# A change to a kernel

A Trainium2 kernel in raw Bass. Each change is traced through the code before it is run; then its result is given, and at the end why.

## The inputs

From the reference program:

~~~python
D_MODEL = 1024
BATCH = 1
SEQ = 512
DEPTH = 1
HEAD_DIM = 64
NSA_HEADS = 8
NSA_KV_GROUPS = 2
SWA_HEADS = 8
SWA_KV_GROUPS = 2
FOX_HEADS = 8
MIX_WIDTH = 8 * HEAD_DIM
N_BRANCH = 3
Q_BLOCK = 128
CMP_LEN = 32
CMP_STRIDE = 16
CMP_HIDDEN = 256
SLC_LEN = 64
SLC_TOPK = 8
NSA_WINDOW = 256
SWA_WINDOW = 128
N_BUCKETS = 32
MAX_DISTANCE = 128
D_FF = 256 * ((8 * D_MODEL // 3 + 255) // 256)
CONV_WIDTH = 3
RMS_EPS = 1e-6
NEG_INF = -1e30
FORCE_SCORE = 1e9
N_QK_GAINS = 6
KV_A = NSA_KV_GROUPS * HEAD_DIM
KV_B = SWA_KV_GROUPS * HEAD_DIM
IN_SPLITS = (
    ('a_q', NSA_HEADS * HEAD_DIM), ('a_kc', KV_A), ('a_vc', KV_A), ('a_ks', KV_A), ('a_vs', KV_A),
    ('a_kw', KV_A), ('a_vw', KV_A), ('a_gate', NSA_HEADS * 3),
    ('b_q', SWA_HEADS * HEAD_DIM), ('b_k', KV_B), ('b_v', KV_B),
    ('c_q', FOX_HEADS * HEAD_DIM), ('c_k', FOX_HEADS * HEAD_DIM), ('c_v', FOX_HEADS * HEAD_DIM),
    ('c_f', FOX_HEADS),
    ('merge', N_BRANCH * D_MODEL),
)
DEPTH_2 = 2
def setup_inputs(seed=0):
    out = dict(first_inputs(seed))
    for name, value in second_inputs(seed + 1).items():
        if name != "x":
            out[name + "_2"] = value
    return out
def setup_inputs(seed=0):
    import zlib
    import numpy as np
    out = dict(_drawn_inputs(seed))
    spreads = {}
    factors = {'qk_gain': 2.922,
     'sinks': 7.727,
     'conv_b': 3.78,
     'b_ada_2': 2.752,
     'q_scale_2': 8.0,
     'k_scale_2': 8.0,
     'sgu_ln_g_2': 25.069,
     'sgu_ln_b_2': 25.059,
     'b_spatial_2': 25.528,
     'w_branch_a_2': 3.224}
    for name, (base, spread) in spreads.items():
        noise = np.random.default_rng([zlib.crc32(name.encode()), seed]).standard_normal(out[name].shape)
        drawn = base * np.exp(spread * noise) if base else spread * noise
        out[name] = jnp.asarray(drawn.astype(out[name].dtype))
    for name, factor in factors.items():
        out[name] = (out[name] * factor).astype(out[name].dtype)
    return out
~~~

## The kernel

This version passes the check below. Parts that the changes do not touch are left out, as marked.

~~~python
from contextlib import ExitStack
import numpy as np
import concourse.bass as bass
from concourse import mybir
F32 = mybir.dt.float32
R32 = mybir.dt.float32r
ACT = mybir.ActivationFunctionType
ALU = mybir.AluOpType
AX = mybir.AxisListType
P = 128
T = 512
TT = T // P
D = 1024
DK = D // P
# ... lines 15 to 26 left out
def shape_constants():
    p = np.arange(P)[:, None]
    c = np.arange(P)[None, :]
    ident = np.eye(P, dtype=np.float32)
    block = ((p // HD) == (c // HD)).astype(np.float32)
# ... lines 32 to 63 left out
    before = (np.arange(P)[:, None] < np.arange(P)[None, :]).astype(np.float32)
# ... lines 65 to 77 left out
class Program:
    def __init__(self, nc, dram):
        self.nc, self.dram, self.previous, self.stages = nc, dram, None, 0
    def sb(self, ctx, name, shape, dtype=F32):
        return ctx.enter_context(self.nc.sbuf_tensor(f"{name}_{self.stages}", shape, dtype))
    def ps(self, ctx, name, shape):
        return ctx.enter_context(self.nc.psum_tensor(f"{name}_{self.stages}", shape, F32))
    def stage(self, *names, pool_dma=()):
        return Stage(self, names, pool_dma)
# ... lines 87 to 92 left out
        self.prog, self.names, self.pool_dma = prog, names + pool_dma, pool_dma
# ... lines 94 to 98 left out
        self.block = nc.Block()
        block = self.block.__enter__()
        before = self.prog.previous
        if before is not None and before.sems:
            @block.sync
            def _(sp):
                for name, sem in zip(before.names, before.sems):
                    if name not in before.pool_dma:
                        sp.sem_clear(sem)
        if before is not None and before.pool_dma:
            @block.gpsimd
            def _(pool):
                for name, sem in zip(before.names, before.sems):
                    if name in before.pool_dma:
                        pool.dma_reset(range(sem.num, sem.num + 1))
                        pool.sem_clear(sem)
# ... lines 115 to 121 left out
class Ring:
# ... lines 123 to 125 left out
        self.loaded = [ctx.enter_context(prog.nc.semaphore(f"weights_loaded_{i}")) for i in range(slots)]
        self.used = ctx.enter_context(prog.nc.semaphore("weights_used"))
        self.plan()
    def plan(self):
        chunks = self.chunks
        self.issued = 0
        total = [0] * self.slots
# ... lines 133 to 185 left out
        def _(act):
            for k in range(src.shape[1]):
                act.copy(hi[:, k, :], src[:, k, :]).then_inc(s["hi_ready"], 1)
        @block.vector
        def _(dve):
            for k in range(src.shape[1]):
                dve.wait_ge(s["hi_ready"], k + 1)
                dve.tensor_tensor(lo[:, k, :], src[:, k, :], hi[:, k, :].bitcast(F32), ALU.subtract)
def rows(w, k=DK):
    return w.rearrange("(k p) n -> p k n", p=P)
def vectors(prog, ring, dst, views):
    nc = prog.nc
    n = dst.shape[-1]
    with ExitStack() as ctx:
        lines = prog.sb(ctx, "lines", [n, P])
        bank = prog.ps(ctx, "lines_turned", [P, P])
        with prog.stage("loaded", "turned") as (block, s):
            @block.sync
            def _(sp):
                for at, count, cols, view in views:
                    sp.dma_start(lines[at:at + count, cols], view).then_inc(s["loaded"], 16)
                if ring:
                    ring.run_ahead(sp, 0)
            @block.tensor
            def _(pe):
                pe.wait_ge(s["loaded"], 16 * len(views))
                pe.transpose(bank[:, 0:n], lines[:, :], prog.ident[0:n, 0:n]).then_inc(s["turned"], 1)
            @block.vector
            def _(dve):
                dve.wait_ge(s["turned"], 1)
                dve.tensor_copy(dst, bank[:, 0:n])
def as_rows(view):
    return view.rearrange("(k p) -> k p", p=P)
ALL, LEFT, RIGHT = slice(0, P), slice(0, HD), slice(HD, P)
def norm_model(prog, src, gain, dst):
    nc = prog.nc
    with ExitStack() as ctx:
# ... lines 223 to 225 left out
        total = prog.ps(ctx, "total", [P, T])
        with prog.stage("squared", "summed", "total_ready", "root_ready", "rstd_ready") as (block, s):
            @block.scalar
            def _(act):
                for k in range(DK):
                    if k >= 2:
                        act.wait_ge(s["summed"], k - 1)
                    act.activation(sq[:, k % 2, :], src[:, k, :], ACT.Square).then_inc(s["squared"], 1)
                act.wait_ge(s["summed"], DK)
                act.activation(root[:, :], total[:, :], ACT.Sqrt, bias=prog.eps[:, 0:1],
                               scale=1.0 / D).then_inc(s["root_ready"], 1)
            @block.tensor
            def _(pe):
                for k in range(DK):
                    pe.wait_ge(s["squared"], k + 1)
                    pe.matmul(total[:, :], prog.ones[:, :], sq[:, k % 2, :], start=(k == 0),
                              stop=(k == DK - 1)).then_inc(s["summed"], 1)
            @block.vector
            def _(dve):
                dve.wait_ge(s["root_ready"], 1)
                dve.reciprocal(rstd[:, :], root[:, :]).then_inc(s["rstd_ready"], 1)
                dve.wait_ge(s["rstd_ready"], 1)
                for k in range(DK):
                    dve.scalar_tensor_tensor(out=dst[:, k, :], in0=src[:, k, :], scalar=gain[:, k:k + 1],
                                             in1=rstd[:, :], op0=ALU.mult, op1=ALU.mult)
def norm_heads(prog, tiles):
    nc = prog.nc
    with ExitStack() as ctx:
# ... lines 254 to 256 left out
        total = prog.ps(ctx, "total", [P, 2, T])
        with prog.stage("squared", "summed", "root_ready", "rstd_ready", "normed") as (block, s):
            @block.scalar
            def _(act):
                def roots(i):
                    n = tiles[i][0].shape[-1]
                    act.wait_ge(s["summed"], i + 1)
# ... lines 264 to 267 left out
                for i, (x, g) in enumerate(tiles):
                    if i >= 2:
                        act.wait_ge(s["summed"], i - 1)
# ... lines 271 to 275 left out
            def _(pe):
                for i, (x, g) in enumerate(tiles):
# ... lines 278 to 281 left out
                    pe.matmul(total[:, i % 2, 0:n], prog.block_ones[:, :], sq[:, i % 2, 0:n], start=True,
                              stop=True).then_inc(s["summed"], 1)
# ... lines 284 to 294 left out
def transpose_tiles(prog, jobs, pieces=1):
    nc = prog.nc
    with ExitStack() as ctx:
        banks = prog.ps(ctx, "turned", [P, 4, T])
# ... lines 299 to 301 left out
        with prog.stage("turned", "emptied_dve", "emptied_act") as (block, s):
            @block.tensor
            def _(pe):
                for j, (sources, dst) in enumerate(jobs):
                    if j >= 4:
                        pe.wait_ge(s["emptied_dve"] if j % 2 == 0 else s["emptied_act"], (j - 4) // 2 + 1)
                    for i, src in enumerate(sources):
                        last = pe.transpose(banks[:, j % 4, i * P:(i + 1) * P], src, prog.ident[:, :])
                    last.then_inc(s["turned"], 1)
            @block.vector
            def _(dve):
                for j in range(0, len(jobs), 2):
                    dve.wait_ge(s["turned"], j + 1)
                    dve.tensor_copy(jobs[j][1], bank(j)).then_inc(s["emptied_dve"], 1)
            @block.scalar
            def _(act):
                for j in range(1, len(jobs), 2):
                    act.wait_ge(s["turned"], j + 1)
                    act.copy(jobs[j][1], bank(j)).then_inc(s["emptied_act"], 1)
def project(prog, ring, tiles, h, first, end):
    nc = prog.nc
    h_hi, h_lo = h
    with ExitStack() as ctx:
        banks = prog.ps(ctx, "products", [P, 4, T])
# ... lines 326 to 332 left out
            def _(sp):
                ring.run_ahead(sp, end)
            @block.tensor
            def _(pe):
                for j in range(len(tiles)):
                    bank = banks[:, j % 4, :]
                    if j >= 4:
                        pe.wait_ge(s["emptied_dve"] if j % 2 == 0 else s["emptied_act"], (j - 4) // 2 + 1)
                    split.product(pe, s, 2 * j, bank, h_hi, h_lo, 0, True, False)
                    split.product(pe, s, 2 * j + 1, bank, h_hi, h_lo, 4, False, True)
# ... lines 343 to 370 left out
def attention(prog, units, beside=None):
    nc = prog.nc
    with ExitStack() as ctx:
        scores = prog.ps(ctx, "scores", [P, 3, T])
        turned = prog.ps(ctx, "turned", [P, 2, T])
        summed = prog.ps(ctx, "summed", [P, 2, T])
# ... lines 377 to 382 left out
        with prog.stage("scores_ready", "logits_ready", "probs_ready", "turned_ready", "probsT_ready",
                        "summed_ready", "out_ready", "dve_step", "pool_step", "folded", "ada_step") as (block, s):
            last_unit = len(units) - 1
            if beside:
                ring, c0, cond, acc = beside
                @block.sync
                def _(sp):
                    ring.run_ahead(sp, c0 + ADA - ADA_FIRST)
                @block.gpsimd
                def _(pool):
                    step = Chain(s["pool_step"], pool)
                    for i in range(ADA - ADA_FIRST):
                        fold_rows(pool, ring, c0 + i, cond, acc[:, i, :], step).then_inc(s["folded"], 1)
# ... lines 396 to 436 left out
            def _(act):
# ... lines 438 to 447 left out
                def copy_turned(u):
# ... lines 449 to 453 left out
                    act.copy(probT[0:r, u % 2, 0:P * len(vs)],
                             turned[0:r, u % 2, 0:P * len(vs)]).then_inc(s["probsT_ready"], 1)
# ... lines 456 to 483 left out
                        link(dve.tensor_tensor(b, a, x["factor"], ALU.mult))
# ... lines 485 to 511 left out
def unit(q, k, n, v, out, bias=None, extra=None, sink=None, minus_sink=None, factor=None, adds=False):
    return dict(q=q, k=k, n=n, v=v, out=out, bias=bias, extra=extra, sink=sink, minus_sink=minus_sink,
                factor=factor, adds=adds)
# ... lines 515 to 519 left out
        def _(pool):
            for h in range(H):
                pool.memset(padded[half(1 - side_of(h)), h, :], 0.0)
        @block.vector
        def _(dve):
            for h in range(0, H, 2):
                dve.tensor_copy(padded[half(side_of(h)), h, :], qT[half(h), h // 2, :])
        @block.scalar
        def _(act):
            for h in range(1, H, 2):
                act.copy(padded[half(side_of(h)), h, :], qT[half(h), h // 2, :])
# ... lines 531 to 583 left out
                def _(sp):
                    for t in range(TT):
                        sp.dma_start(x_tok[:, t, :], d["x"][0, t * P:(t + 1) * P, :]).then_inc(s["loaded"], 16)
                    sp.wait_ge(s["loaded"], 16 * TT)
# ... lines 588 to 594 left out
                def _(dve):
                    for g in (0, 2, 4):
                        dve.tensor_scalar(gains[:, g:g + 1], gains[:, g:g + 1], HD ** -0.5, None, ALU.mult)
# ... lines 598 to 616 left out
            def _(sp):
                ring.clear(sp)
# ... lines 619 to 640 left out
            def _(dve):
                dve.memset(tab[32:33, :], MASKED).then_inc(s["filled"], 1)
                dve.wait_ge(s["filled"], 1)
                dve.wait_ge(s["loaded"], 32)
                for h in range(H):
                    last = dve.tensor_copy(tab_wide[:, h, :], tab[:, h:h + 1].to_broadcast([33, P]))
                last.then_inc(s["wide"], 1)
            @block.tensor
            def _(pe):
                pe.wait_ge(s["wide"], 1)
                for h in range(H):
                    if h >= 2:
                        pe.wait_ge(s["line_ready"], h - 1)
                    pe.matmul(spread[:, h % 2, 0:L_TAB], tab_wide[:, h, :], hot[:, :], start=True,
                              stop=True).then_inc(s["spread_ready"], 1)
# ... lines 656 to 683 left out
def mixer_a(prog, ring, at, h, oT, gains):
    nc, d = prog.nc, prog.dram
    with ExitStack() as ctx:
# ... lines 687 to 713 left out
            def _(act):
                act.activation(w_tok[:, :, P:P + 3 * H], w_tok[:, :, P:P + 3 * H], ACT.Sigmoid)
# ... lines 716 to 718 left out
            def _(dve):
                for h in range(H):
                    g = w_tok[:, 0, P + 3 * h:P + 3 * h + 1]
                    dve.tensor_scalar(factors[:, h:h + 1], g, prog.seen, None, ALU.mult)
# ... lines 723 to 747 left out
        for h in range(H):
            g = h // 4
            for t in range(TT):
# ... lines 751 to 754 left out
                factor = factors[:, h:h + 1] if t == 0 else w_tok[:, t, P + 3 * h:P + 3 * h + 1]
# ... lines 756 to 761 left out
def compress(prog, ring, at, cT, kcT, vc):
    nc, d = prog.nc, prog.dram
    with ExitStack() as ctx:
# ... lines 765 to 768 left out
        banks = prog.ps(ctx, "hidden", [P, 4, T])
# ... lines 770 to 775 left out
            def _(sp):
                for which in range(2):
                    sp.dma_start(w2[:, which, :, :], rows(d["cmp_w2"][0, which], 2)).then_inc(s["loaded"], 16)
                ring.run_ahead(sp, at["cmp_w1"] + 2)
# ... lines 780 to 821 left out
            def _(act):
                for j in range(4):
                    act.wait_ge(s["hidden_ready"], j + 1)
                    act.activation(hid[:, j // 2, j % 2, :], banks[:, j, 0:2 * N_CMP],
                                   ACT.Gelu_apprx_tanh).then_inc(s["gelu_ready"], 1)
# ... lines 827 to 838 left out
            def _(sp):
                sp.dma_start(sinks[:, 0, :], d["sinks"].to_broadcast([P, H])).then_inc(s["loaded"], 16)
            @block.vector
            def _(dve):
                dve.wait_ge(s["loaded"], 16)
                dve.tensor_scalar(sinks[:, 1, :], sinks[:, 0, :], -1.0, None, ALU.mult)
# ... lines 845 to 891 left out
                def _(sp):
                    sp.dma_start(fb[:, :], d["forget_bias"].rearrange("a h -> h a")).then_inc(s["loaded"], 16)
                @block.scalar
                def _(act):
                    link = Chain(s["step"], act)
                    act.wait_ge(s["loaded"], 16)
                    link(act.activation(work[:, 0, :], f[:, :], ACT.Identity, bias=fb[:, 0:1]))
                    link(act.activation(work[:, 1, :], work[:, 0, :], ACT.Abs))
                    link(act.activation(work[:, 1, :], work[:, 1, :], ACT.Exp, scale=-1.0))
                    act.activation(work[:, 1, :], work[:, 1, :], ACT.Ln, bias=1.0).then_inc(s["logs_ready"], 1)
                @block.gpsimd
                def _(pool):
                    pool.memset(right[:, :, :], 0.0).then_inc(s["ones_ready"], 1)
                    pool.memset(left[:, :], 0.0).then_inc(s["ones_ready"], 1)
# ... lines 906 to 936 left out
def merge_branches(prog, ring, c0, h, oT, y, n_branch):
# ... lines 938 to 941 left out
    with ExitStack() as ctx:
# ... lines 943 to 952 left out
        with prog.stage(*Split.SEMS, "branch_made", "gate_ready", "part_ready", "added", "y_rounded") as (block, s):
            @block.sync
            def _(sp):
                ring.run_ahead(sp, c0 + DK)
# ... lines 957 to 996 left out
            def _(dve):
                def weigh(i):
                    m, b = i // n_branch, i % n_branch
                    total = whole[:, m % 2, :]
# ... lines 1001 to 1006 left out
                    dve.tensor_tensor(dst, branch_ps[:, i % 2, :], gate[:, i % 2, :], ALU.mult).then_inc(s["added"], 1)
                    dve.wait_ge(s["added"], i - m)
                    if b >= 1:
                        dve.wait_ge(s["part_ready"], i)
                    dve.tensor_tensor(total, total, dst, ALU.add).then_inc(s["part_ready"], 1)
# ... lines 1012 to 1023 left out
def residual_product(prog, ring, c0, y, xT, factor=None):
    nc = prog.nc
    with ExitStack() as ctx:
        banks = prog.ps(ctx, "banks", [P, 4, T])
# ... lines 1028 to 1032 left out
        with prog.stage(*Split.SEMS, "added") as (block, s):
            @block.sync
            def _(sp):
                ring.run_ahead(sp, c0 + 2)
            @block.tensor
            def _(pe):
                for m in range(DK):
                    if m >= 4:
                        pe.wait_ge(s["added"], m - 3)
                    for half in range(2):
                        split.product(pe, s, 2 * m + half, banks[:, m % 4, :], *y, 4 * half, half == 0, half == 1)
            @block.scalar
            def _(act):
                for i in range(2 * DK):
                    split.round(act, s, i)
            @block.vector
            def _(dve):
                def add(m):
                    dve.wait_ge(s["piece_used"], 2 * m + 2)
                    scale = 1.0 if factor is None else factor[:, m:m + 1]
                    dve.scalar_tensor_tensor(out=xT[:, m, :], in0=banks[:, m % 4, :], scalar=scale, in1=xT[:, m, :],
                                             op0=ALU.mult, op1=ALU.add).then_inc(s["added"], 1)
# ... lines 1055 to 1060 left out
def conv_ffn(prog, ring, at, hT, xT, conv_w, conv_b):
    nc = prog.nc
    with ExitStack() as ctx:
# ... lines 1064 to 1078 left out
            def _(sp):
                ring.run_ahead(sp, c0 + FT // 2)
# ... lines 1081 to 1137 left out
        banks = prog.ps(ctx, "down", [P, 4, T])
        c1 = at["w_down"]
        with prog.stage("made", "added") as (block, s):
            @block.sync
            def _(sp):
                ring.run_ahead(sp, c1 + DK)
            @block.tensor
            def _(pe):
                for m in range(DK):
                    ring.wait(pe, c1 + m)
                    w = ring.slot(c1 + m, FT, P)
                    if m >= 4:
                        pe.wait_ge(s["added"], m - 3)
# ... lines 1151 to 1157 left out
            def _(dve):
                for m in range(DK):
                    dve.wait_ge(s["made"], m + 1)
                    dve.tensor_tensor(xT[:, m, :], banks[:, m % 4, :], xT[:, m, :], ALU.add).then_inc(s["added"], 1)
# ... lines 1162 to 1166 left out
EXPERTS, TOP, GROUPS, TOP_GROUPS = 64, 8, 8, 4
# ... lines 1168 to 1173 left out
ADA, ADA_FIRST = 12, 4
SHIFT1, SCALE1, GATE1, SHIFT2, SCALE2, GATE2 = [i * DK for i in range(6)]
# ... lines 1176 to 1249 left out
        last = pe.matmul(bank[:, j:j + 1], acc[:, j * P:(j + 1) * P], prog.ones[:, 0:1], start=True, stop=True)
    return last
def modulation(prog, ring, c0, bias, cond, mod):
    n = ADA_FIRST * 4
    with ExitStack() as ctx:
        acc = prog.sb(ctx, "ada_acc", [P, ADA_FIRST, 512])
        bank = prog.ps(ctx, "mod_ps", [P, n])
        with prog.stage("ada_ready", "made", "step") as (block, s):
            @block.sync
            def _(sp):
                ring.run_ahead(sp, c0 + ADA_FIRST)
            @block.tensor
            def _(pe):
                for i in range(ADA_FIRST):
                    pe.wait_ge(s["ada_ready"], i + 1)
                    sum_columns(prog, pe, acc[:, i, :], bank[:, 4 * i:4 * i + 4]).then_inc(s["made"], 1)
# ... lines 1266 to 1274 left out
def modulate(prog, xT, hT, mod, scale, shift):
    with prog.stage("read") as (block, s):
        @block.vector
        def _(dve):
            for k in range(DK):
                dve.tensor_scalar(hT[:, k, :], xT[:, k, :], mod[:, scale + k:scale + k + 1],
                                  mod[:, shift + k:shift + k + 1], ALU.mult, ALU.add).then_inc(s["read"], 1)
        @block.scalar
        def _(act):
            for k in range(DK):
                act.wait_ge(s["read"], k + 1)
                act.mul(xT[:, k, :], xT[:, k, :], ALPHA)
def layer_norm(prog, xT, gain, shift, experts=None):
    nc = prog.nc
    with ExitStack() as ctx:
# ... lines 1290 to 1293 left out
        total = prog.ps(ctx, "total", [P, 2, T])
        with prog.stage("total_ready", "mean_ready", "centred", "squared", "summed", "root_ready",
# ... lines 1296 to 1298 left out
                def _(sp):
                    experts.load_shared(sp)
            @block.tensor
            def _(pe):
# ... lines 1303 to 1305 left out
                for k in range(DK):
                    pe.wait_ge(s["squared"], k + 1)
                    pe.matmul(total[:, 1, :], prog.ones[:, :], sq[:, k % 2, :], start=(k == 0),
                              stop=(k == DK - 1)).then_inc(s["summed"], 1)
            @block.scalar
            def _(act):
                for k in range(DK):
                    act.wait_ge(s["centred"], k + 1)
                    if k >= 2:
                        act.wait_ge(s["summed"], k - 1)
                    act.activation(sq[:, k % 2, :], xT[:, k, :], ACT.Square).then_inc(s["squared"], 1)
                act.wait_ge(s["summed"], DK)
                act.activation(root[:, :], total[:, 1, :], ACT.Sqrt, bias=prog.ln_eps[:, 0:1],
                               scale=1.0 / D).then_inc(s["root_ready"], 1)
# ... lines 1320 to 1323 left out
            def _(dve):
                dve.wait_ge(s["total_ready"], 1)
                dve.tensor_scalar(mean[:, :], total[:, 0, :], 1.0 / D, None, ALU.mult).then_inc(s["mean_ready"], 1)
                dve.wait_ge(s["mean_ready"], 1)
                for k in range(DK):
                    dve.tensor_tensor(xT[:, k, :], xT[:, k, :], mean[:, :], ALU.subtract).then_inc(s["centred"], 1)
# ... lines 1330 to 1335 left out
def rotate(prog, tiles):
    nc, d = prog.nc, prog.dram
    with ExitStack() as ctx:
        turned = prog.sb(ctx, "rotated", [P, 2, T])
        banks = prog.ps(ctx, "swapped", [P, 2, T])
        cos, sin, swap = prog.cos, prog.sin, prog.swap
        with prog.stage("swapped", "sin_ready", "cos_ready", "done") as (block, s):
            @block.tensor
            def _(pe):
                for i, x in enumerate(tiles):
                    if i >= 2:
                        pe.wait_ge(s["sin_ready"], i - 1)
                    pe.matmul(banks[:, i % 2, :], swap, x, start=True, stop=True).then_inc(s["swapped"], 1)
            @block.vector
            def _(dve):
                for i, x in enumerate(tiles):
                    dve.wait_ge(s["swapped"], i + 1)
                    dve.tensor_tensor(turned[:, i % 2, :], banks[:, i % 2, :], sin, ALU.mult).then_inc(s["sin_ready"], 1)
# ... lines 1354 to 1356 left out
                    dve.tensor_tensor(x, x, turned[:, i % 2, :], ALU.add).then_inc(s["done"], 1)
# ... lines 1358 to 1383 left out
def spatial_gating(prog, ring, at, l, h, oT, acc, bias, mod):
    nc, d = prog.nc, prog.dram
    with ExitStack() as ctx:
# ... lines 1387 to 1405 left out
        banks = prog.ps(ctx, "mixed", [P, 2, T])
        with prog.stage("loaded", "mod_made", "gelu_v", "step", "moments_ready", "root_ready") as (block, s):
            @block.tensor
            def _(pe):
                sum_columns(prog, pe, acc[:, :, :].rearrange("p i n -> p (i n)"), mod_ps).then_inc(s["mod_made"], 1)
            @block.sync
            def _(sp):
                sp.dma_start(w_s[:, :, :], d["w_spatial_2"][l].rearrange("g i j -> i g j")).then_inc(s["loaded"], 16)
                sp.dma_start(b_s[:, :], d["b_spatial_2"][l]).then_inc(s["loaded"], 16)
                sp.dma_start(pairs[:, :], d["cst_pairs"]).then_inc(s["loaded"], 16)
                sp.dma_start(affine[:, 0, :], d["sgu_ln_g_2"][bass.ds(l, 1), :].to_broadcast([P, SGU])).then_inc(s["loaded"], 16)
                sp.dma_start(affine[:, 1, :], d["sgu_ln_b_2"][bass.ds(l, 1), :].to_broadcast([P, SGU])).then_inc(s["loaded"], 16)
                sp.wait_ge(s["loaded"], 80)
# ... lines 1419 to 1483 left out
        bank = prog.ps(ctx, "router_ps", [P, TT, EXPERTS])
# ... lines 1485 to 1490 left out
            def _(sp):
                sp.dma_start(d["tokens"].rearrange("(t p) n -> p t n", p=P), h_tok[:, :, :]).then_inc(s["stored"], 16)
                sp.wait_ge(s["stored"], 16)
# ... lines 1494 to 1509 left out
            def _(act):
                act.wait_ge(s["made"], 1)
                act.activation(score[:, :, :], bank[:, :, :], ACT.Sigmoid).then_inc(s["scored"], 1)
                for m in range(2):
                    act.wait_ge(s["gate_made"], m + 1)
                    act.activation(silu[:, m, :], gate_ps[:, m, :], ACT.Silu).then_inc(s["silu_ready"], 1)
# ... lines 1516 to 1559 left out
def make_lists(prog, experts, hid, acc, weight, sel, seat, info, plan, base):
    nc, d = prog.nc, prog.dram
    with ExitStack() as ctx:
        before, index, token = prog.before, prog.index, prog.token
# ... lines 1564 to 1573 left out
        cols = prog.sb(ctx, "cols", [P, 20])
# ... lines 1575 to 1581 left out
        with prog.stage("counted", "cols_ready", "turned", "step", "down_made", "copied") as (block, s):
            @block.tensor
            def _(pe):
# ... lines 1585 to 1592 left out
                for j in range(2 * TT):
                    t, side = j // 2, j % 2
# ... lines 1595 to 1603 left out
                last.then_inc(s["turned"], 1)
            @block.scalar
            def _(act):
                for j in range(2 * TT):
                    t, side = j // 2, j % 2
                    act.wait_ge(s["down_made"], j + 1)
                    act.copy(acc[:, t, side * 512:(side + 1) * 512], down_ps[:, j % 4, :]).then_inc(s["copied"], 1)
            @block.vector
            def _(dve):
# ... lines 1613 to 1645 left out
                def whole_unit(x, expert, seat_at):
                    scalar(more[:, :], wholes_to[:, :], x, ALU.is_le)
                    link(dve.tensor_reduce(expert, more[:, :], AX.X, ALU.add))
                    tensors(more[:, :], more[:, :], wholes_to[:, :], ALU.mult)
                    link(dve.tensor_reduce(col_of["from"], more[:, :], AX.X, ALU.max))
                    tensors(seat_at, x, col_of["from"], ALU.subtract)
                    scalar(seat_at, seat_at, float(P), ALU.mult)
                def odd_unit(x, expert, seat_at):
                    scalar(more[:, :], odd_to[:, :], x, ALU.is_le)
                    link(dve.tensor_reduce(expert, more[:, :], AX.X, ALU.add))
# ... lines 1656 to 1658 left out
                    link(dve.tensor_reduce(seat_at, fewer[:, :], AX.X, ALU.add))
# ... lines 1660 to 1690 left out
                dve.wait_ge(s["turned"], 1)
# ... lines 1692 to 1697 left out
                for t in range(TT):
                    link(dve.tensor_tensor_scan(turn[:, t, :], one, sel[:, t, :], 0.0, ALU.mult, ALU.add))
                    link(dve.tensor_tensor(turn[:, t, :], turn[:, t, :], sel[:, t, :], ALU.subtract))
                    link(dve.tensor_scalar(col[:, 2:3], token[:, t:t + 1], float(TOP), -float(ABSENT), ALU.mult, ALU.add))
# ... lines 1702 to 1705 left out
def routed_experts(prog, experts, seat, info, plan, base):
    nc, d = prog.nc, prog.dram
    with ExitStack() as ctx:
# ... lines 1709 to 1712 left out
        x = prog.sb(ctx, "x_seats", [P, 2, D])
        xT = prog.sb(ctx, "x_turned", [P, 2, DK, P])
# ... lines 1715 to 1717 left out
        y = prog.sb(ctx, "y_seats", [P, 2, D])
# ... lines 1719 to 1724 left out
        with prog.stage("matched", "found", "noted", "read_noted", "turned", "copied_dve", "copied_act",
# ... lines 1726 to 1771 left out
            def _(pool):
                def gather(r, b):
# ... lines 1774 to 1776 left out
                    if past(j, 2):
                        pool.wait_ge(s["turned"], j - 1)
# ... lines 1779 to 1782 left out
                def scatter(r, b):
# ... lines 1784 to 1789 left out
                    pool.indirect_dma_start(d["results"],
# ... lines 1791 to 1794 left out
                last_token, last_row = pool.to_reg(T - 1), pool.to_reg(TOP * T - 1)
# ... lines 1796 to 1813 left out
            def _(pe):
# ... lines 1815 to 1825 left out
                def turn(r, b):
# ... lines 1827 to 1831 left out
                    for k in range(DK):
                        last = pe.transpose(turn_ps[:, k // 4, (k % 4) * P:(k % 4 + 1) * P], x[:, b, k * P:(k + 1) * P],
                                            prog.ident[:, :])
                    last.then_inc(s["turned"], 1)
                def up(r, b):
# ... lines 1837 to 1843 left out
                    for k in range(DK):
                        for i, part in enumerate((ALL,) if b == 0 else halves):
                            made = pe.matmul(up_ps[part, b, :].rearrange("p (h n) -> p h n", h=2), xT[:, b, k, part],
# ... lines 1847 to 1849 left out
                def turn_hidden(r, b):
# ... lines 1851 to 1854 left out
                    for k in range(2):
                        last = pe.transpose(hid_ps[:, k * P:(k + 1) * P], hid[:, b, k * P:(k + 1) * P], prog.ident[:, :])
                    last.then_inc(s["hid_turned"], 1)
                def down(r, b):
# ... lines 1859 to 1862 left out
                    for side in range(2):
                        if past(j, 1):
                            pe.wait_ge(s["y_dve"] if side == 0 else s["y_act"], j)
                        for k in range(2):
                            for i, part in enumerate((ALL,) if b == 0 else halves):
                                made = pe.matmul(y_ps[part, side, :], hidT[:, b, k * P + part.start:k * P + part.stop],
                                                 experts.down(b + i)[:, k, side * 512:(side + 1) * 512],
# ... lines 1870 to 1901 left out
            def _(act):
                def copy(r, b):
                    j = 2 * r + b
                    act.wait_ge(s["turned"], j + 1)
                    if past(r, 1):
                        all_waited(act, up_made[b], r)
                    act.copy(xT[:, b, 4:8, :].rearrange("p k n -> p (k n)"), turn_ps[:, 1, :]).then_inc(s["copied_act"], 1)
# ... lines 1909 to 1951 left out
            def _(dve):
                def match(r, b):
# ... lines 1954 to 1957 left out
                    for t in range(TT):
                        for i, e in enumerate(es):
                            part = ALL if b == 0 else halves[i]
                            at = base[:, b, bass.ds((b + 1) * r + i, 1)]
                            last = dve.tensor_scalar(seats[:, b, t, part], prog.count[:, 0:part.stop - part.start], at,
                                                     seat[:, t, bass.ds(e, 1)], ALU.add, ALU.is_equal)
                    last.then_inc(s["matched"], 1)
                def keep(r, b):
# ... lines 1966 to 1969 left out
                    for i, part in enumerate((ALL,) if b == 0 else halves):
                        last = dve.tensor_scalar(read_at[part, b:b + 1], find_ps[part, 4 * i:4 * i + 1], float(ABSENT),
                                                 None, ALU.add)
                    last.then_inc(s["read_noted"], 1)
                    for i, part in enumerate((ALL,) if b == 0 else halves):
                        last = dve.tensor_copy(note[part, bass.ds(j, 1), :].rearrange("p a n -> p (a n)"),
                                               find_ps[part, 4 * i:4 * i + 3])
                    last.then_inc(s["noted"], 1)
                def copy(r, b):
                    j = 2 * r + b
                    dve.wait_ge(s["turned"], j + 1)
                    if past(r, 1):
                        all_waited(dve, up_made[b], r)
                    dve.tensor_copy(xT[:, b, 0:4, :].rearrange("p k n -> p (k n)"),
# ... lines 1984 to 2019 left out
                match(2, 1)
                def both(r):
                    keep(r + 1, 0)
                    product(r, 0)
                    weigh(r - 1, 1)
                    copy(r, 1)
                    match(r + 2, 0)
                    keep(r + 1, 1)
                    product(r, 1)
                    weigh(r, 0)
                    copy(r + 1, 0)
                    match(r + 2, 1)
                both(1)
# ... lines 2033 to 2084 stand in the diff
        small = prog.sb(ctx, "small_2", [P, 11 * DK + 2])
        mod = prog.sb(ctx, "mod", [P, 6 * DK])
        b_ada, cond = small[:, 0:6 * DK], small[:, 6 * DK:7 * DK]
        norms = small[:, 7 * DK:11 * DK].rearrange("p (i k) -> p i k", i=4)
        qk = small[:, 11 * DK:11 * DK + 2]
        rope = prog.sb(ctx, "rope", [P, 2 * T + P])
        router = prog.sb(ctx, "router", [P, DK * EXPERTS])
        rb = prog.sb(ctx, "router_bias", [P, EXPERTS])
        prog.cos, prog.sin, prog.swap = rope[:, 0:T], rope[:, T:2 * T], rope[:, 2 * T:2 * T + P]
        rw = router[:, :].rearrange("p (k n) -> p k n", k=DK)
        lists = prog.sb(ctx, "lists", [P, P + (TT + 1) * P + 1 + TT])
        prog.before = lists[:, 0:P]
        prog.count = lists[:, P:P + (TT + 1) * P]
        prog.index = lists[:, P + (TT + 1) * P:P + (TT + 1) * P + 1]
        prog.token = lists[:, P + (TT + 1) * P + 1:P + (TT + 1) * P + 1 + TT]
        with prog.stage("loaded") as (block, s):
            @block.sync
            def _(sp):
                sp.dma_start(lists[:, :], d["cst_lists"]).then_inc(s["loaded"], 16)
                sp.dma_start(rope[:, :], d["cst_rope"]).then_inc(s["loaded"], 16)
                sp.wait_ge(s["loaded"], 32)
        prog.finish()
        with nc.Fori(0, LAYERS) as l:
            with ExitStack() as mixer:
                chunks, at = second_chunks(d, l)
                ring = Ring(prog, mixer, chunks, 4, DK * 512)
                with prog.stage("loaded") as (block, s):
                    @block.sync
                    def _(sp):
                        sp.dma_start(rw, d["router_w_2"][l].rearrange("(k p) n -> p k n", p=P)).then_inc(s["loaded"], 16)
                        sp.dma_start(rb[:, :], d["router_bias_2"][bass.ds(l, 1), :].to_broadcast([P, EXPERTS])).then_inc(s["loaded"], 16)
                        sp.wait_ge(s["loaded"], 32)
                vectors(prog, ring, small[:, :],
# ... lines 2118 to 2120 left out
                        + [(11 * DK + i, 1, cols, d[name][bass.ds(l, 1), :]) for i, name in enumerate(("q_scale_2", "k_scale_2"))
                           for cols in (LEFT, RIGHT)])
                with prog.stage("none") as (block, s):
                    @block.vector
                    def _(dve):
                        dve.tensor_scalar(qk[:, 0:1], qk[:, 0:1], HD ** -0.5, None, ALU.mult)
                    @block.scalar
                    def _(act):
                        act.activation(cond, cond, ACT.Silu)
                modulation(prog, ring, at["ada"], b_ada, cond, mod)
                h = split_pair(prog, mixer)
                oT = prog.sb(mixer, "oT_m", [P, 2, 4, T])
                with ExitStack() as whole:
                    hT = prog.sb(whole, "hT_m", [P, DK, T])
                    modulate(prog, xT, hT, mod, SCALE1, SHIFT1)
                    split_tiles(prog, hT, *h)
                with ExitStack() as rest:
                    acc = prog.sb(rest, "ada_rest", [P, ADA - ADA_FIRST, 512])
                    self_attention(prog, ring, at, h, oT[:, 0, :, :], qk, cond, acc)
                    spatial_gating(prog, ring, at, l, h, oT[:, 1, :, :], acc, b_ada, mod)
                y = [prog.sb(mixer, name, [P, DK, T], R32) for name in ("y_hi", "y_lo")]
                merge_branches(prog, ring, at["merge"], h, oT, y, 2)
                residual_product(prog, ring, at["w_out"], y, xT, mod[:, GATE1:GATE1 + DK])
                with prog.stage("none") as (block, s):
                    @block.sync
                    def _(sp):
                        ring.clear(sp)
            with ExitStack() as moe:
                experts = Experts(prog, moe, l)
                layer_norm(prog, xT, norms[:, 0, :], norms[:, 1, :], experts)
                weight = prog.sb(moe, "weight", [P, TT, EXPERTS])
                sel = prog.sb(moe, "chosen", [P, TT, EXPERTS])
                seat = prog.sb(moe, "seat", [P, TT, EXPERTS])
                info = prog.sb(moe, "info", [P, TT, EXPERTS, 3])
                base = prog.sb(moe, "base", [P, 2, P])
                plan = moe.enter_context(nc.sbuf_tensor(f"plan_{prog.stages}", [1, 2 * P + 1], mybir.dt.int32))
                acc = prog.sb(moe, "acc", [P, TT, D])
                with ExitStack() as early:
                    hT = prog.sb(early, "hT_e", [P, DK, T])
                    modulate(prog, xT, hT, mod, SCALE2, SHIFT2)
                    h_tok = prog.sb(early, "h_tok", [P, TT, D])
                    hid = prog.sb(early, "hid_shared", [P, 2, T])
                    by_turns = h_tok[:, :, :].rearrange("p t (k a) -> p t a k", k=DK)
                    transpose_tiles(prog, [([hT[:, m, t * P:(t + 1) * P] for m in range(4 * j, 4 * j + 4)],
                                            by_turns[:, t, j * SEATS:(j + 1) * SEATS, :]) for t in range(TT) for j in range(2)], DK)
# ... lines 2166 to 2173 stand in the diff
                        experts.clear(sp)
            layer_norm(prog, xT, norms[:, 2, :], norms[:, 3, :])
            prog.finish()
def store(prog, xT, out):
    nc = prog.nc
    with ExitStack() as ctx:
        x_tok = prog.sb(ctx, "x_tok", [P, TT, D])
        transpose_tiles(prog, [([xT[:, m, t * P:(t + 1) * P] for m in range(4 * j, 4 * j + 4)],
                                x_tok[:, t, j * 512:(j + 1) * 512]) for t in range(TT) for j in range(2)])
        with prog.stage("stored") as (block, s):
            @block.sync
            def _(sp):
                for t in range(TT):
                    sp.dma_start(out[0, t * P:(t + 1) * P, :], x_tok[:, t, :]).then_inc(s["stored"], 16)
                sp.wait_ge(s["stored"], 16 * TT)
def build(nc, dram, out):
    prog = Program(nc, dram)
    dram["scratch"] = nc.dram_tensor("scratch", [H, P * L_TAB], F32, kind="Internal").ap()
    dram["tokens"] = nc.dram_tensor("tokens", [T, D], F32, kind="Internal").ap()
    dram["results"] = nc.dram_tensor("results", [T * TOP, D], F32, kind="Internal").ap()
    with ExitStack() as ctx:
        square = prog.sb(ctx, "square", [P, CST_W])
        prog.ones = prog.sb(ctx, "ones", [P, P])
        prog.zeros = prog.sb(ctx, "zeros", [P, T])
        prog.eps = prog.sb(ctx, "eps", [P, 1])
        prog.ln_eps = prog.sb(ctx, "ln_eps", [P, 1])
        prog.ident = square[:, IDENT:IDENT + P]
        prog.block_ones = square[:, BLOCK:BLOCK + P]
        prog.window = square[:, WIN:WIN + P]
        prog.causal = square[:, CAUSAL:CAUSAL + T]
        prog.seen = square[:, SEEN:SEEN + 1]
        prog.fox = square[:, FOXSEL:FOXSEL + H]
        xT = prog.sb(ctx, "xT", [P, DK, T])
        with prog.stage("loaded") as (block, s):
            @block.sync
            def _(sp):
                sp.dma_start(square[:, :], dram["cst_square"]).then_inc(s["loaded"], 16)
                sp.wait_ge(s["loaded"], 16)
            @block.gpsimd
            def _(pool):
                pool.memset(prog.ones[:, :], 1.0)
                pool.memset(prog.zeros[:, :], 0.0)
                pool.memset(prog.eps[:, :], RMS_EPS)
                pool.memset(prog.ln_eps[:, :], LN_EPS)
        first_block(prog, xT)
        second_block(prog, xT)
        store(prog, xT, out)
# ... lines 2221 to 2226 left out
def kernel(**inputs):
# ... lines 2228 to 2233 left out
    for name, a in given.items():
        arrays[f"in_{name}_dram"] = a
        dram[name] = nc.dram_tensor(f"in_{name}_dram", a.shape, mybir.dt.from_np(a.dtype), kind="ExternalInput").ap()
    out = nc.dram_tensor("out_0_dram", (1, T, D), F32, kind="ExternalOutput").ap()
    build(nc, dram, out)
    return run_bass_kernel_spmd(nc, [arrays], core_ids=[0]).results[0]["out_0_dram"]
~~~

## The check

Each version is built for the chip and then run in the instruction-level simulator with its race detector on. The run must end, and the outputs must be finite and agree with the reference within bounds. A version can fail by a data race, a semaphore race, a deadlock, NaN or inf, wrong values, a read of memory that it has not written, or a refusal by the build. The simulator fills memory that was never written with NaN and refuses most reads of bytes that still belong to an earlier tile.

## Change 1, to the kernel above

~~~diff
--- before.py
+++ after.py
@@ -2033,52 +2033,50 @@
                 with dve.Fori(2, end + 1) as r:
                     both(r)
                 weigh(end, 1)
-def combine(prog, acc):
+def combine(prog, acc, xT, factor):
     nc, d = prog.nc, prog.dram
     results = d["results"].rearrange("(t p r) n -> t p r n", p=P, r=TOP)
-    with ExitStack() as ctx:
-        rows_sb = prog.sb(ctx, "rows_sb", [P, 2, TOP, 512])
-        total = prog.sb(ctx, "total", [P, 2, 512])
-        with prog.stage("loaded_0", "loaded_1", "summed", "added") as (block, s):
-            loaded = (s["loaded_0"], s["loaded_1"])
+    half_r = TOP // 2
+    with ExitStack() as ctx:
+        rows_sb = prog.sb(ctx, "rows_sb", [P, 3, half_r, D])
+        banks = prog.ps(ctx, "turned_sum", [P, DK, T])
+        with prog.stage("loaded_0", "loaded_1", "loaded_2", "paired", "turned") as (block, s):
+            loaded = (s["loaded_0"], s["loaded_1"], s["loaded_2"])
             @block.sync
             def _(sp):
                 for j in range(2 * TT):
-                    t, side = j // 2, j % 2
-                    if j >= 2:
-                        sp.wait_ge(s["summed"], j - 1)
-                    sp.dma_start(rows_sb[:, j % 2, :, :],
-                                 results[t, :, :, side * 512:(side + 1) * 512]).then_inc(loaded[j % 2], 16)
+                    t, part = j // 2, j % 2
+                    if j >= 3:
+                        sp.wait_ge(s["turned"], DK * (j - 2))
+                    sp.dma_start(rows_sb[:, j % 3, :, :],
+                                 results[t, :, part * half_r:(part + 1) * half_r, :]).then_inc(loaded[j % 3], 16)
+            @block.tensor
+            def _(pe):
+                for j in range(2 * TT):
+                    t, part = j // 2, j % 2
+                    cols = slice(t * P, (t + 1) * P)
+                    if part == 0:
+                        for m in range(DK):
+                            pe.matmul(banks[:, m, cols], acc[:, t, m * P:(m + 1) * P], prog.ident[:, :], start=True,
+                                      stop=False)
+                    pe.wait_ge(s["paired"], j + 1)
+                    for m in range(DK):
+                        for r in range(2):
+                            last = pe.matmul(banks[:, m, cols], rows_sb[:, j % 3, r, m * P:(m + 1) * P], prog.ident[:, :],
+                                             start=False, stop=(part == 1 and r == 1))
+                        last.then_inc(s["turned"], 1)
             @block.vector
             def _(dve):
+                def pair(j):
+                    dve.wait_ge(loaded[j % 3], 16 * (j // 3 + 1))
+                    dve.tensor_tensor(rows_sb[:, j % 3, 0:2, :], rows_sb[:, j % 3, 0:2, :], rows_sb[:, j % 3, 2:4, :],
+                                      ALU.add).then_inc(s["paired"], 1)
                 for j in range(2 * TT):
-                    t, side = j // 2, j % 2
-                    dve.wait_ge(loaded[j % 2], 16 * (j // 2 + 1))
-                    dve.tensor_reduce(total[:, j % 2, :], rows_sb[:, j % 2, :, :].rearrange("p r n -> p n r"), AX.X,
-                                      ALU.add).then_inc(s["summed"], 1)
-                    dve.wait_ge(s["summed"], j + 1)
-                    to = acc[:, t, side * 512:(side + 1) * 512]
-                    dve.tensor_tensor(to, to, total[:, j % 2, :], ALU.add)
-def add_tokens(prog, acc, xT, factor):
-    nc = prog.nc
-    with ExitStack() as ctx:
-        banks = prog.ps(ctx, "turned_acc", [P, 4, T])
-        with prog.stage("turned", "added") as (block, s):
-            @block.tensor
-            def _(pe):
+                    pair(j)
                 for m in range(DK):
-                    if m >= 4:
-                        pe.wait_ge(s["added"], m - 3)
-                    for t in range(TT):
-                        last = pe.transpose(banks[:, m % 4, t * P:(t + 1) * P], acc[:, t, m * P:(m + 1) * P],
-                                            prog.ident[:, :])
-                    last.then_inc(s["turned"], 1)
-            @block.vector
-            def _(dve):
-                for m in range(DK):
-                    dve.wait_ge(s["turned"], m + 1)
-                    dve.scalar_tensor_tensor(out=xT[:, m, :], in0=banks[:, m % 4, :], scalar=factor[:, m:m + 1],
-                                             in1=xT[:, m, :], op0=ALU.mult, op1=ALU.add).then_inc(s["added"], 1)
+                    dve.wait_ge(s["turned"], DK * (2 * TT - 1) + m + 1)
+                    dve.scalar_tensor_tensor(out=xT[:, m, :], in0=banks[:, m, :], scalar=factor[:, m:m + 1],
+                                             in1=xT[:, m, :], op0=ALU.mult, op1=ALU.add)
 def second_block(prog, xT):
     nc, d = prog.nc, prog.dram
     with ExitStack() as ctx:
@@ -2166,8 +2164,7 @@
                     route(prog, experts, rw, rb, hT, h_tok, weight, sel, hid)
                     make_lists(prog, experts, hid, acc, weight, sel, seat, info, plan, base)
                 routed_experts(prog, experts, seat, info, plan, base)
-                combine(prog, acc)
-                add_tokens(prog, acc, xT, mod[:, GATE2:GATE2 + DK])
+                combine(prog, acc, xT, mod[:, GATE2:GATE2 + DK])
                 with prog.stage("none") as (block, s):
                     @block.sync
                     def _(sp):
~~~

### Trace

1. Hunks in order.
   - `combine` gains `xT, factor`.
   - `rows_sb` goes from `[P, 2, TOP, 512]` to `[P, 3, half_r, D]`, and `total` goes away.
   - `banks` becomes PSUM `[P, DK, T]`.
   - The semaphores are now `loaded_0..2`, `paired` and `turned`.
   - The SP loop loads half of the eight rows of a token tile at full width, into slot `j % 3`.
   - A PE loop turns `acc` and the row sums by identity matmuls.
   - The DVE adds row pairs in place, then updates `xT` from PSUM.
   - `add_tokens` and its stage are removed.
   - The caller passes `mod[:, GATE2:GATE2 + DK]`.

2. Load shapes. `results` is viewed as `t p r n`. For j = 0 the source is `results[0, :, 0:4, :]`, `[128, 4, 1024]`. For j = 5 it is t = 2, rows 4:8. For j = 7 it is t = 3, rows 4:8. The destination `rows_sb[:, j % 3, :, :]` is `[128, 4, 1024]`, and the shapes agree. Each tile t receives rows 0..7 exactly once. The row number is token·8 + r, the same meaning as in the removed loads.

3. Load semaphores. The j values on slot 0 are 0, 3, 6, on slot 1 they are 1, 4, 7, and on slot 2 they are 2, 5. The DVE waits `16 * (j // 3 + 1)`: 16 for 0..2, 32 for 3..5, 48 for 6 and 7. Can two loads on one semaphore be in flight together, which the Trainium skill's DMA page warns against because partial increments mix? Load 3 is issued only after `turned >= 8 * (3 - 2) = 8`. That needs PE trip 0 finished, which needed `paired >= 1`, which followed the DVE's wait for the full 16 of load 0. Load 7 waits for 40, the end of trip 4, the previous user of slot 1. One load per semaphore is in flight at a time.

4. Slot reuse as memory. Slot 0 is read by the DVE (rows 0:4), written by the DVE (rows 0:2) and read by the PE (rows 0:2). Does `turned >= 8` cover all three? The increments of trip 0 sit on `last`, the r = 1 matmul of each m, so the eighth belongs to m = 7. The skill's TensorE page says matmuls start and complete in program order, so the increment on the last one covers the r = 0 ones too. The DVE add precedes through `paired`. Rows 2:4, which the PE never touches, are released by the same chain: DVE add, `paired`, PE, `turned`, SP.

5. DVE to PE. `pair(j)` writes `rows_sb[:, j % 3, 0:2, :]` and carries the increment itself. The PE waits `paired >= j + 1` before reading that slot. The DVE is the only incrementer, once per j, so the value names exactly j + 1 completed adds. The output coincides with in0 element by element, and in1 is the disjoint pair 2:4. `tensor_tensor` has no two-port mode, so the overlap rule for split halves does not apply. Both inputs start on partition 0. The operation is legal.

6. Deadlock? SP issues 0, 1, 2 freely. The DVE pairs 0, the PE runs trip 0, `turned` reaches 8 and load 3 goes. In the middle, load 5 waits for 24, the end of trip 2, which needs only load 2. Load 7 waits for 40, the end of trip 4, which needs load 4. Trip 7 takes `turned` to 64. The DVE does not wait on `turned` until all pairs are done, and the PE does not wait on the DVE's final reads. There is no cycle.

7. The matmul as a transpose. Stationary `acc[:, t, m*128:(m+1)*128]` is tokens × features, and moving `prog.ident` is 128 × 128. `lhsT.T @ rhs` gives features × tokens, which is what `banks[:, m, cols]` must hold for `xT[:, m, :]`. The row sums use the same orientation. Arithmetic: acc + (r0+r2) + (r1+r3) + (r4+r6) + (r5+r7), all eight rows plus acc. Operands are plain F32, as in the printed `sum_columns` product. Only rounding order changes. Non-finite values would now spread along a row, but the old sum would already have delivered them to an output.

8. Written bits. Bank m holds 512 fp32, exactly 2 KiB, so m selects a bank and t a column range. At t = 0 the acc matmul with `start=True` clears the bits of bank m and sets those of columns 0:128, and four `start=False` matmuls (parts 0 and 1, r = 0 and 1) add. At t = 1 `start=True` clears the whole bank's bits, columns 0:128 included. Could a later matmul then overwrite the t = 0 sums? The PE issues trip 2 only after trip 1 ended tile 0 with `stop=True`, and nothing writes columns 0:128 again. The skill's PSUM page says only bits are cleared, not data. Eight groups are open together, but each in its own bank. At t = 3 columns 384:512 behave alike. The sums survive.

9. PSUM collision in the tail. The DVE reads whole bank m after `turned >= 56 + m + 1`. Value 57 is trip 7, m = 0, r = 1, the last write to bank 0. While the DVE reads bank 0 the PE may write banks 1..7. For m = 7 the wait is 64, the final value. No PE write to bank m remains after its threshold, so no same-bank overlap exists. Each instruction has one tensor input from PSUM, the other tensor `xT` and the scalar `factor` being in SBUF.

10. PSUM space. `[P, 8, 512]` F32 takes all 16 KiB. Anything still live in the `moe` scope would refuse the build. The printed allocations there are all `prog.sb` or `sbuf_tensor`, and the enclosing scopes print only SBUF. The body of `Experts` is left out. `routed_experts` runs in the same scope and indexes two banks of `turn_ps`, two of `up_ps`, two of `y_ps`, plus `hid_ps` and `find_ps`. If those last two take a bank each, that is already eight. This suggests that `Experts` holds none.

11. SBUF space. Old: 32 KiB + 4 KiB. New: 3·4·1024·4 = 48 KiB, growth 12 KiB. The `early` scope, closed before this, held at least `hT` 16, `h_tok` 16 and `hid` 4 KiB plus the temporaries of `route` and `make_lists`. The size of `Experts` is left out, so no total can be formed. This stays a residual risk.

12. Removed items. `summed` and `added` have no remaining waits. The caller no longer names `add_tokens`. `acc` was written in earlier stages and is only read here. `total` is not referenced. All loads are awaited by the DVE, and `turned` is awaited at 64, so the next stage's clears meet no pending increment. Whether the scatters into `results` finish inside `routed_experts` depends on lines left out, and the read of `results` begins at the same place as before.

13. Weighing. The riskiest new access is the `start=True` of a later tile in a bank that already holds finished columns. It is closed by the in-order PE loop with `stop=(part == 1 and r == 1)` ending each tile first. Next is the load into slot `j % 3`, closed by `sp.wait_ge(s["turned"], DK * (j - 2))`. What remains is space that cannot be totalled. The forecast is that this version passes.

Verdict before the run: it passes the check (chance of passing: 85 in 100).

### Result

The version passed the check. It also gave the right result on a Trainium2 chip.

## Why change 1 passed

A near version failed with a data race:

~~~text
PsumBankConflict: PSUM bank conflict (core 0): DVE READ(turned_sum_70) and the earlier PE WRITE(turned_sum_70) both use PSUM bank 0, partitions 0-31, and nothing orders them: the earlier instruction is PE instruction #7164 and engine DVE is only synchronized with PE instructions through #7149.
Prior Instruction I-18368 :  PE Matmult out=[dt.float32@turned_sum_70_set+128:[[4096, 128], [1, 128]]] in=[dt.float32@square_0_set:[[905, 128], [1, 128]], dt.float32@acc_65_set+1024:[[4096, 128], [1, 128]]] start_tensor_calc=True stop_tensor_calc=False tile_size=(128, 128) tile_position=(0, 0) 
[cut]
~~~

From that version to this one:

~~~diff
--- before.py
+++ after.py
@@ -2072,15 +2072,10 @@
                     dve.tensor_tensor(rows_sb[:, j % 3, 0:2, :], rows_sb[:, j % 3, 0:2, :], rows_sb[:, j % 3, 2:4, :],
                                       ALU.add).then_inc(s["paired"], 1)
-                def add(t):
-                    cols = slice(t * P, (t + 1) * P)
-                    for m in range(DK):
-                        dve.wait_ge(s["turned"], 2 * DK * t + DK + m + 1)
-                        dve.scalar_tensor_tensor(out=xT[:, m, cols], in0=banks[:, m, cols], scalar=factor[:, m:m + 1],
-                                                 in1=xT[:, m, cols], op0=ALU.mult, op1=ALU.add)
                 for j in range(2 * TT):
                     pair(j)
-                    if j >= 2 and j % 2 == 0:
-                        add(j // 2 - 1)
-                add(TT - 1)
+                for m in range(DK):
+                    dve.wait_ge(s["turned"], DK * (2 * TT - 1) + m + 1)
+                    dve.scalar_tensor_tensor(out=xT[:, m, :], in0=banks[:, m, :], scalar=factor[:, m:m + 1],
+                                             in1=xT[:, m, :], op0=ALU.mult, op1=ALU.add)
 def second_block(prog, xT):
     nc, d = prog.nc, prog.dram
~~~

The place most likely to break is the read of `banks`. One bank holds all four token tiles of a feature block: `cols` only picks columns inside bank m. A finished tile therefore shares its bank with the next tile's writes.

The near version's `add(0)` waits for `turned` at 8 + m + 1, which is 9 for m = 0, and reads bank 0. The PE does not wait for that read: after trip 1 it issues the t = 1 `acc` matmuls before `pe.wait_ge(s["paired"], j + 1)`.

The message names that write: `turned_sum_70` at +128 (tile 1), `acc_65` at +1024 (t = 1, m = 0). Value 9 covers PE through #7149. Fourteen matmuls for m = 1..7 follow, then #7164.

Here `dve.wait_ge(s["turned"], DK * (2 * TT - 1) + m + 1)` waits for 57 + m, attached to bank m's last matmul, so no PE write to that bank remains. The deciding rule is the PSUM page's: engines collide by bank and quadrant, disjoint columns included. The message applies the same rule. The simulator and chip runs both passed.

The trace in hindsight. Step 9 decided it: value 57 + m follows the last write to bank m, and 64 closes m = 7. Step 6 has a slip: "which needs only load 2" is false, since trip 2 waits for `paired >= 3` and so needs loads 0, 1 and 2; the absence of a cycle stands. Step 13 ranked later-tile `start=True` as riskiest, although the near version broke on the bank read of step 9. Steps 10 and 11 rested on left-out allocations, and step 12 left the scatters' completion open. The pass settles that PSUM and SBUF fit, and the simulator found no race on `results`.

To carry over. When several tiles accumulate in column ranges of one PSUM bank, check that another engine's read of a finished range waits for the bank's last matmul, or that later matmuls wait for the read.
